# A change to a kernel

A Trainium2 kernel in Tile for eight cores. Each change is traced through the code before it is run; then its result is given, and at the end why.

## The inputs

From the reference program:

~~~python
D_MODEL = 1024
BATCH = 1
SEQ = 512
DEPTH = 2
N_A = DEPTH // 2
N_B = DEPTH - N_A
PLE_DIM = 256
SSM_WIDTH = D_MODEL
SSM_GROUP = 16
SSM_GROUPS = SSM_WIDTH // SSM_GROUP
SSM_STATE = 64
SSM_CHUNK = 128
DT_MIN = 0.001
DT_MAX = 0.1
HEAD_DIM = 64
V_DIM = 2 * HEAD_DIM
N_HEADS = D_MODEL // V_DIM
ATTN_WIDTH = N_HEADS * V_DIM
Q_BLOCK = 128
REL_BUCKETS = 32
REL_MAX_EXACT = REL_BUCKETS // 2
REL_MAX_DIST = 128
EPS = 1e-6
NEG_INF = -1e30
kernel_name = "yoco_s5_diffattn_hybrid"
_drawn_inputs = setup_float32
def setup_float32(seed: int = 0) -> dict:
    key = jax.random.key(0)
    ks = iter(jax.random.split(key, 40))
    def nrm(shape, std):
        return jax.random.normal(next(ks), shape, jnp.float32) * std
    def gain(shape):
        return 1.0 + nrm(shape, 0.02)
    E, G, P, C = SSM_WIDTH, SSM_GROUPS, SSM_STATE, SSM_GROUP
    inp = {}
    inp['x'] = nrm((BATCH, SEQ, D_MODEL), 1.0)
    inp['p'] = nrm((DEPTH, BATCH, SEQ, PLE_DIM), 1.0)
    inp['a_norm_g'] = gain((N_A, D_MODEL))
    inp['a_w_in'] = nrm((N_A, D_MODEL, 2 * E), D_MODEL ** -0.5)
    inp['a_lam_re'] = -0.5 + nrm((N_A, G, P), 0.01)
    inp['a_lam_im'] = jnp.float32(math.pi) * jnp.arange(P, dtype=jnp.float32) + nrm((N_A, G, P), 0.01)
    inp['a_log_dt'] = jax.random.uniform(next(ks), (N_A, G), jnp.float32, math.log(DT_MIN), math.log(DT_MAX))
    inp['a_b_re'] = nrm((N_A, G, P, C), (2 * C) ** -0.5)
    inp['a_b_im'] = nrm((N_A, G, P, C), (2 * C) ** -0.5)
    inp['a_c_re'] = nrm((N_A, G, C, P), 0.5)
    inp['a_c_im'] = nrm((N_A, G, C, P), 0.5)
    inp['a_d'] = nrm((N_A, E), 1.0)
    inp['a_w_glu'] = nrm((N_A, E, 2 * E), E ** -0.5)
    inp['a_w_out'] = nrm((N_A, E, D_MODEL), E ** -0.5)
    inp['kv_norm_g'] = gain((D_MODEL,))
    inp['w_k'] = nrm((D_MODEL, N_HEADS * 2 * HEAD_DIM), D_MODEL ** -0.5)
    inp['w_v'] = nrm((D_MODEL, N_HEADS * V_DIM), D_MODEL ** -0.5)
    inp['k_norm_g'] = gain((HEAD_DIM,))
    inp['b_norm_g'] = gain((N_B, D_MODEL))
    inp['b_w_in'] = nrm((N_B, D_MODEL, N_HEADS * 2 * HEAD_DIM + ATTN_WIDTH), D_MODEL ** -0.5)
    inp['b_q_norm_g'] = gain((N_B, HEAD_DIM))
    inp['b_lam_q1'] = nrm((N_B, HEAD_DIM), 0.1)
    inp['b_lam_k1'] = nrm((N_B, HEAD_DIM), 0.1)
    inp['b_lam_q2'] = nrm((N_B, HEAD_DIM), 0.1)
    inp['b_lam_k2'] = nrm((N_B, HEAD_DIM), 0.1)
    inp['b_subln_g'] = gain((N_B, V_DIM))
    inp['b_w_out'] = nrm((N_B, ATTN_WIDTH, D_MODEL), ATTN_WIDTH ** -0.5)
    inp['rel_bias'] = nrm((REL_BUCKETS, N_HEADS), 0.5)
    inp['ple_w_proj'] = nrm((DEPTH, PLE_DIM, D_MODEL), 0.5 * PLE_DIM ** -0.5)
    inp['ple_w_gate'] = nrm((DEPTH, D_MODEL, D_MODEL), D_MODEL ** -0.5)
    return inp
def setup_float32(seed=0):
    import zlib
    import numpy as np
    out = dict(_drawn_inputs(seed))
    spreads = {}
    factors = {'a_norm_g': 7.872,
     'a_lam_re': 8.0,
     'kv_norm_g': 5.733,
     'k_norm_g': 8.0,
     'b_norm_g': 5.893,
     'b_q_norm_g': 8.0,
     'b_lam_q1': 5.462,
     'b_lam_k1': 8.0,
     'b_subln_g': 8.0}
    for name, (base, spread) in spreads.items():
        noise = np.random.default_rng([zlib.crc32(name.encode()), seed]).standard_normal(out[name].shape)
        drawn = base * np.exp(spread * noise) if base else spread * noise
        out[name] = __import__('jax').numpy.asarray(drawn.astype(out[name].dtype))
    for name, factor in factors.items():
        out[name] = (out[name] * factor).astype(out[name].dtype)
    return out
def setup_inputs():
    return {k: jnp.asarray(v).astype(jnp.bfloat16) for k, v in setup_float32(0).items()}
~~~

## The kernel

This version passes the check below. Parts that the changes do not touch are left out, as marked.

~~~python
import math
import ml_dtypes
import numpy as np
import concourse.bass as bass
import concourse.tile as tile
from concourse import mybir
from concourse.replica_groups import PhysicalAddress, get_dma_mask_from_physical, logical_to_physical_core_id
F32 = mybir.dt.float32
F16 = mybir.dt.float16
BF = mybir.dt.bfloat16
A = mybir.AluOpType
AF = mybir.ActivationFunctionType
AX = mybir.AxisListType
GROUPS = [list(range(8))]
EPS = 1e-6
LAM_INIT = 0.8 - 0.6 * math.exp(-0.3)
TWO_PI = 6.283185
def input_shard_spec():
    s = ("core_a", "core_b", "hbm")
    return {
        "x": (None, s, None),
        "p": (None, None, s, None),
# ... lines 23 to 34 left out
def _bucket(rel):
    n = max(rel, 0)
    if n < 16:
        return n
    nf = np.float32(n)
    v = np.log(nf / np.float32(16)) / np.float32(math.log(128 / 16)) * np.float32(16)
    return min(16 + int(np.float32(v)), 31)
# ... lines 42 to 57 left out
def kernel(tc, ins, outs):
    nc = tc.nc
    out = outs[0]
    V, S, G, PE, SP = nc.vector, nc.scalar, nc.gpsimd, nc.tensor, nc.sync
# ... lines 62 to 67 left out
    with ExitStack() as es:
# ... lines 69 to 72 left out
        dr = es.enter_context(tc.tile_pool(name="dr", bufs=1, space=bass.MemoryType.DRAM))
        es.enter_context(nc.allow_non_contiguous_dma(reason="small parameter layouts"))
        es.enter_context(nc.allow_low_precision(reason="fp16 activations"))
        def bank(name, shape=None, dt=F32):
            return ps.tile(shape or [128, 512], dt, name=name, tag="b")
        ET = mybir.EngineType
# ... lines 79 to 82 left out
        AG = dict(repeat="R p f -> S p R f")
        A2A = dict(rearrange="R p S f -> S p R f")
        def open_(dsts, stream):
            cm = tc.collective(replica_groups=GROUPS, shared_outs=dsts, sems=len(dsts), stream=stream)
            return cm, cm.__enter__(), dsts
        def push(opened, first, srcs, **kw):
            cm, cc, dsts = opened
            these = list(zip(dsts[first:], srcs, cc.sems[first:]))
            incs = [cc.remote_dma_broadcast_einops(d, s_, remote_sem=rs, **kw) for d, s_, rs in these]
            for (d, _, rs), inc in zip(these, incs):
                cc.wait_inc(rs, inc, acquire=[d])
        def send_(opened, srcs, between=None, **kw):
            cm, cc, dsts = opened
            incs = []
            for d, s_, rs in zip(dsts, srcs, cc.sems):
                if len(incs) == 2 and between:
                    between()
                incs.append(cc.remote_dma_broadcast_einops(d, s_, remote_sem=rs, **kw))
            for d, rs, inc in zip(dsts, cc.sems, incs):
                cc.wait_inc(rs, inc, acquire=[d])
            cm.__exit__(None, None, None)
        xt0 = sb.tile([128, 4, 8, 2, 64], F16, name="xt0")
        yallt = sb.tile([128, 4, 8, 128], F16, name="yallt")
        yall = [yallt[:, h] for h in range(4)]
        y2a = sb.tile([128, 8, 64], F16, name="y2a")
        xallt = sb.tile([128, 4, 8, 2, 64], F16, name="xallt")
        xall = [xallt[:, i] for i in range(4)]
        stall = sb.tile([128, 8, 2, 64], F16, name="stall")
        o2a = sb.tile([128, 8, 64], F16, name="o2a")
        V1 = sb.tile([16, 128], BF, name="V1")
        ldt = sb.tile([4, 2], BF, name="ldt")
        cst = sb.tile([128, 73], F32, name="cst")
        bt = sb.tile([128, 2, 4, 16], BF, name="bt")
        ct_n = sb.tile([128, 2, 64], BF, name="ct_n")
        xo = sb.tile([64, 1024], BF, name="xo")
        idb = sb.tile([128, 128], BF, name="idb")
        SP.dma_start(out=xo[:], in_=ins["x"][0])
        S.dma_start(out=idb[:], in_=id_d[:, :])
        SP.dma_start(out=V1[0:4, :], in_=ins["a_lam_re"][0].rearrange("(q g) p -> q (g p)", g=2))
        SP.dma_start(out=V1[4:8, :], in_=ins["a_lam_im"][0].rearrange("(q g) p -> q (g p)", g=2))
        S.dma_start(out=V1[8:16, :], in_=ins["a_norm_g"][0].rearrange("(k p) -> k p", p=128))
        wproj = sb.tile([128, 2, 2, 1024], BF, name="wproj")
        wpr = ins["ple_w_proj"][0].rearrange("(k p) n -> p k n", p=128)
        S.dma_start(out=wproj[:, 0, 0], in_=wpr[:, 0])
        G.dma_start(out=ldt[:], in_=ins["a_log_dt"][0, :].rearrange("(q g) -> q g", g=2))
        G.dma_start(out=cst[:], in_=cst_d[:, :])
        c0 = open_([xt0[:, h].rearrange("p r k t -> p r (k t)") for h in range(4)], "c0")
        pid = SP.partition_id()
        wuz = sb.tile([128, 8, 2, 128], BF, name="wuz", tag="wa")
# ... lines 132 to 138 left out
        V2 = sb.tile([19, 128], BF, name="V2")
        rb = sb.tile([33, 1], BF, name="rb")
        lv = sb.tile([1, 4, 64], BF, name="lv")
        V.memset(rb[:], -1e30)
        two = lambda ap: ap.unsqueeze(1).to_broadcast([1, 2, 64])
        dcol = sb.tile([128, 1], BF, name="dcol")
        dcf = sb.tile([128, 1], F32, name="dcf")
        SP.dma_start(out=dcol[:], in_=ins["a_d"][0, :].rearrange("(p o) -> p o", o=1))
        dum = sb.tile([128, 1], F32, name="dum")
        V.memset(dum[:], 1.0)
        dum2 = sb.tile([128, 1], F32, name="dum2")
        def preload(f):
            S.activation(dum2[:], dum[:], f)
        preload(AF.Exp)
        W = sb.tile([128, 2, 9, 2, 16, 4], F16, name="W")
        KB = sb.tile([128, 8, 128], F16, name="KB")
        XW = sb.tile([128, 2, 8, 4, 2, 16], F16, name="XW")
        id16 = sb.tile([128, 128], F16, name="id16")
        ones = sb.tile([128, 128], BF, name="ones")
        bones = sb.tile([128, 128], BF, name="bones")
        k64 = sb.tile([1, 128], BF, name="k64")
# ... lines 160 to 162 left out
        wm = sb.tile([128, 512], BF, name="wm")
# ... lines 164 to 166 left out
        mgc = sb.tile([128, 2], F32, name="mgc")
# ... lines 168 to 171 left out
        S4 = [psS.tile([128, 512], F32, name=f"S4{i}", tag=f"S4{i}") for i in range(4)]
        def warm(n, b=0):
            for _ in range(n):
                PE.matmul(S4[b][:], lhsT=ones[:], rhs=wm[:], start=True, stop=True)
        ncst = cst[:, 0:9]
        mcst = cst[:, 9:73]
        ssx = sb.tile([64, 1], F32, name="ssx")
        rsx = sb.tile([64, 1], F32, name="rsx")
        junk = rot.tile([128, 1024], BF, name="junk", tag="big")
        xn = sb.tile([64, 1024], F16, name="xn")
        ldw = sb.tile([4, 2, 64], BF, name="ldw")
# ... lines 183 to 189 left out
        pv = sb.tile([128, 20], F32, name="pv")
# ... lines 191 to 193 left out
        dt_ = sb.tile([128, 4], F32, name="dt_")
        S.activation(dt_[:], ld, AF.Exp)
        aa = sb.tile([128, 4], F32, name="aa")
        th = sb.tile([128, 4], F32, name="th")
        na = sb.tile([128, 9, 4], F32, name="na")
        mg = sb.tile([128, 9, 4], F32, name="mg")
        MAGIC = 12582912.0
        angS = sb.tile([128, 2, 36], F32, name="angS")
        rndS = sb.tile([128, 2, 36], F32, name="rndS")
# ... lines 203 to 205 left out
        hvx = sb.tile([64, 1], F32, name="hvx")
        ntx = sb.tile([64, 1], F32, name="ntx")
# ... lines 208 to 222 left out
        scS = sb.tile([128, 2, 36], F32, name="scS")
        S.activation(scS[:], angS[:], AF.Sin, scale=TWO_PI)
        t8 = sb.tile([128, 4], F32, name="t8")
        t8r = sb.tile([128, 4], F32, name="t8r")
# ... lines 227 to 229 left out
        ang = sb.tile([128, 2, 256], F32, name="ang")
        rnd = sb.tile([128, 2, 256], F32, name="rnd")
# ... lines 232 to 238 left out
        fm = sb.tile([128, 8, 4], F32, name="fm")
# ... lines 240 to 246 left out
        pw = sb.tile([128, 2, 36], F32, name="pw")
# ... lines 248 to 252 left out
        pws = sb.tile([128, 3, 9, 4], F16, name="pws")
        xh0 = [sb.tile([128, 4, 64], F16, name=f"xh0{h}") for h in range(2)]
# ... lines 255 to 275 left out
        R = sb.tile([128, 4, 2, 64], F32, name="R")
        def rot_setup():
            G.tensor_copy(
                R[:].rearrange("p q r k -> p q (r k)"),
                mg[:, 8].unsqueeze(2).to_broadcast([128, 4, 128]),
            )
            G.memset(R[:, :, :, 0:1], 0.0)
            G.tensor_tensor(ang[:, 0], ang[:, 0], rnd[:, 0], A.subtract)
# ... lines 284 to 288 left out
        wg = sb.tile([128, 8, 2, 128], BF, name="wg")
        pt = sb.tile([64, 2, 256], BF, name="pt")
        wout = sb.tile([128, 8, 1024], BF, name="wout", tag="wo")
        wgate = sb.tile([128, 8, 1024], BF, name="wgate", tag="wgt")
        wkv = sb.tile([128, 8, 2, 128], BF, name="wkv")
        wqz = sb.tile([128, 8, 2, 128], BF, name="wqz")
        oh = sb.tile([33, 640], BF, name="oh")
        sel = sb.tile([16, 512], BF, name="sel")
# ... lines 297 to 312 left out
        sc = sb.tile([128, 3, 4, 64], F16, name="sc")
# ... lines 314 to 318 left out
        CP = sb.tile([128, 2, 16, 4], BF, name="CP")
# ... lines 320 to 325 left out
        S.activation(ang[:, 1], ang[:, 0], AF.Abs)
        S.activation(scf[:, 0], ang[:, 0], AF.Sin, scale=TWO_PI)
        S.activation(scf[:, 1], ang[:, 1], AF.Sin, scale=-TWO_PI, bias=mgc[:, 0:1])
        S.activation(scf[:, 2], ang[:, 0], AF.Sin, scale=-TWO_PI)
        gg = sb.tile([128, 7, 8, 4], F32, name="gg")
        b8 = lambda ap: ap.unsqueeze(1).to_broadcast([128, 8, 4])
# ... lines 332 to 338 left out
        TX = sb.tile([128, 4, 8, 4, 16], F16, name="TX")
        def cprod(eng, dst, coef, mat, n):
            eng.tensor_tensor(
                dst,
                coef.unsqueeze(3).to_broadcast([128, n, 4, 16]),
                mat.unsqueeze(1).to_broadcast([128, n, 4, 16]),
                A.mult,
            )
        def cadd(eng, dst, T, r):
            for g2 in range(2):
                pr = slice(64 * g2, 64 * g2 + 64)
                eng.tensor_tensor(
                    dst[pr, r, :, :, g2].rearrange("p n q c -> p (n q) c"),
                    T[pr, 2 * r].rearrange("p n q c -> p (n q) c"),
                    T[pr, 2 * r + 1].rearrange("p n q c -> p (n q) c"),
                    A.add,
                )
        XS = sb.tile([128, 2, 8, 128], F16, name="XS")
        def xs_transpose(xp, r, n0, n1):
            for n in range(n0, n1):
                PE.transpose(xp[:, n - n0], XW[:, r, n].rearrange("p q g c -> p (q g c)"), id16[:])
        def wprod(eng, dst, coef, mat):
            eng.tensor_tensor(
                dst,
                coef.unsqueeze(2).to_broadcast([128, 9, 16, 4]),
                mat.unsqueeze(1).to_broadcast([128, 9, 16, 4]),
                A.mult,
            )
        def wadd(eng, r):
            for g2 in range(2):
                pr = slice(64 * g2, 64 * g2 + 64)
                eng.tensor_tensor(
                    W[pr, r, :, g2].rearrange("p n c q -> p n (c q)"),
                    TW[pr, 2 * r].rearrange("p n c q -> p n (c q)"),
                    TW[pr, 2 * r + 1].rearrange("p n c q -> p n (c q)"),
                    A.add,
                )
        TW = sb.tile([128, 4, 9, 16, 4], F16, name="TW", tag="wb")
# ... lines 377 to 387 left out
        def pu_part(k0, k1):
            for k in range(k0, k1):
                PE.matmul(pu[:], lhsT=wuz[:, k, 0], rhs=xt0[:, k // 2, :, k % 2], start=k == 0, stop=k == 7)
        u = sb.tile([128, 8, 64], F16, name="u")
# ... lines 392 to 405 left out
        did = sb.tile([128, 128], F16, name="did")
# ... lines 407 to 419 left out
        Sv = sb.tile([128, 4, 2, 64], F16, name="Sv")
        for q in range(4):
            S.copy(Sv[:, q].rearrange("p r k -> p (r k)"), S4[q][:, 0:128])
        P1 = sb.tile([128, 4, 2, 64], F16, name="P1")
        P2 = sb.tile([128, 4, 2, 64], F16, name="P2")
        gt = sb.tile([128, 4, 2, 64], F16, name="gt")
        H = sb.tile([128, 4, 2, 64], F16, name="H")
        Q1 = sb.tile([128, 4, 2, 64], F16, name="Q1")
        Q2 = sb.tile([128, 4, 2, 64], F16, name="Q2")
        def hv(t_, h):
            return t_[:, 2 * h : 2 * h + 2]
        def fl(t_, h):
            return hv(t_, h).rearrange("p q r k -> p (q r k)")
        def rotate(d1, d2, src, h, e2, e1):
            sch = sc[:, :, 2 * h : 2 * h + 2]
            ea, eb = e2 if isinstance(e2, tuple) else (e2, e2)
            ea.tensor_tensor(hv(d2, h)[:, :, 0], hv(src, h)[:, :, 1], sch[:, 0], A.mult)
            eb.tensor_tensor(hv(d2, h)[:, :, 1], hv(src, h)[:, :, 0], sch[:, 2], A.mult)
            e1.tensor_tensor(
                hv(d1, h), hv(src, h), sch[:, 1].unsqueeze(2).to_broadcast([128, 2, 2, 64]), A.mult
            )
# ... lines 441 to 446 left out
        G.dma_start(out=oh[:], in_=oh_d[:, :])
        G.dma_start(out=rb[0:32, :], in_=ins["rel_bias"][:, :])
# ... lines 449 to 455 left out
        def pz_part(k0, k1):
            for k in range(k0, k1):
                PE.matmul(pz[:], lhsT=wuz[:, k, 1], rhs=xt0[:, k // 2, :, k % 2], start=k == 0, stop=k == 7)
# ... lines 459 to 479 left out
        tz = sb.tile([128, 512], F32, name="tz", tag="f2a")
        S.activation(tz[:], pz[:], AF.Tanh, scale=0.5)
        yp = bank("yp", [128, 8, 64])
        for tau in range(8):
# ... lines 484 to 499 left out
        y = [sb.tile([128, 128], F16, name=f"y{h}") for h in range(4)]
# ... lines 501 to 509 left out
        def gate_part(k0, k1, i):
            for k in range(k0, k1):
                SP.dma_start(out=half(wgate, k, k + 1, i)[:, 0], in_=half(wgt_r, k, k + 1, i)[:, 0])
        gate_part(3, 4, 0)
        zz = sb.tile([128, 512], F32, name="zz", tag="f2b")
        V.scalar_tensor_tensor(zz[:], tz[:], 1.0, pz[:], A.add, A.mult)
        def transpose_own(dst, src, n, ident, dt, scale=1.0):
            tp = bank("tpo", [128, n, 64], dt)
            for k in range(n):
                PE.transpose(tp[:, k], src[:, k * 128 : (k + 1) * 128], ident[0:64, 0:64])
            S.mul(dst, tp[:], scale)
        xoT = sb.tile([128, 8, 64], BF, name="xoT")
        transpose_own(xoT[:], xo[:], 8, idb, BF)
        pTt = []
        for l in range(2):
            pT = sb.tile([128, 2, 64], BF, name=f"pT{l}")
            transpose_own(pT[:], pt[:, l], 2, idb, BF, scale=1.0 - 0.5 * l)
            pTt.append(pT)
        pp = sb.tile([128, 8, 64], F16, name="pp")
        ppt = [sb.tile([128, 512], F16, name=f"ppt{l}") for l in range(2)]
        def ple_proj(l):
            pps = bank("pps", [128, 8, 64])
            for c in range(8):
                for k in range(2):
                    PE.matmul(
                        pps[:, c],
                        lhsT=wproj[:, l, k, c * 128 : (c + 1) * 128],
                        rhs=pTt[l][:, k],
                        start=k == 0,
                        stop=k == 1,
                    )
            S.mul(pp[:], pps[:], 0.5)
        def ple_tok(l, o_):
            for k in range(2):
                for a in range(2):
                    PE.matmul(
                        o_[64 * a : 64 * a + 64, :], lhsT=pTt[l][:, k],
                        rhs=wproj[:, l, k, 512 * a : 512 * a + 512], start=k == 0, stop=k == 1,
                    )
            S.mul(ppt[l][:], o_, 0.5 + 0.5 * l)
        warm(3)
        scr = dr.tile([128 * 640], BF, name="scr")
        TB = sb.tile([128, 512], BF, name="TB")
        skew = scr[127 : 127 + 128 * 639].rearrange("(p f) -> p f", f=639)[:, 0:512]
        y2 = sb.tile([128, 8, 64], F16, name="y2")
        y2f = y2[:].rearrange("p s f -> p (s f)")
        for h in range(4):
# ... lines 557 to 562 left out
            tb = rot.tile([128, 128], F32, name="tb")
            S.activation(tb[:], pgb[:], AF.Tanh, scale=0.5)
            ts_ = slice(128 * h, 128 * h + 128)
            V.scalar_tensor_tensor(tb[:], tb[:], 1.0, zz[:, ts_], A.add, A.mult)
# ... lines 567 to 573 left out
        pv2 = sb.tile([128, 19], F32, name="pv2")
# ... lines 575 to 577 left out
        line = sb.tile([128, 640], BF, name="line")
# ... lines 579 to 590 left out
        lp2 = sb.tile([1, 2, 64], F32, name="lp2")
        V.tensor_tensor(lp2[:], lv[:, 0::2], lv[:, 1::2], A.mult)
        lse = sb.tile([1, 2], F32, name="lse")
        onef = sb.tile([1, 128], F32, name="onef")
        V.memset(onef[:], 1.0)
        epsf = sb.tile([1, 1], F32, name="epsf")
        V.memset(epsf[:], 1024.0 * EPS)
        V.reduce_sum(lse[:], lp2[:], axis=AX.X)
        gsub = sb.tile([128, 1], F32, name="gsub")
        V.tensor_scalar(gsub[:], g_sub, 0.5 * (1.0 - LAM_INIT), None, A.mult)
        gq8 = sb.tile([128, 1], F32, name="gq8")
# ... lines 602 to 610 left out
        wkvf = sb.tile([128, 8, 2, 128], F16, name="wkvf")
        wqzf = sb.tile([128, 8, 2, 128], F16, name="wqzf", tag="wb")
        def square64(sq, xs, h):
            S.activation(sq[:, 4 * h : 4 * h + 4], xs, AF.Square)
        def sumsq64(sp_, sq, h):
            for c in range(4 * h, 4 * h + 4):
                PE.matmul(sp_[:], lhsT=ones[:], rhs=sq[:, c], start=c == 0, stop=c == 7)
        def meansq64(sp_, name):
            ms = sb.tile([128, 64], F32, name=name + "ms")
            V.tensor_scalar(ms[:], sp_[:], 1.0 / 1024, EPS, A.mult, A.add)
            return ms
        def mm64(o_, w, act, c0, c1):
            for c in range(c0, c1):
                for k in range(8):
                    PE.matmul(
                        o_[:, c - c0],
                        lhsT=w[:, k, c * 128 : (c + 1) * 128],
                        rhs=act[:, k],
                        start=False,
                        stop=k == 7,
                        skip_group_check=True,
                    )
        def layer_tail(res, wo, act, wgt, name, middle):
            x1 = sb.tile([128, 8, 64], F16, name=name + "x1", tag="tx1")
            sq = sb.tile([128, 8, 64], BF, name=name + "sq1", tag="tsq")
# ... lines 636 to 645 left out
            def sums(h):
                for c in range(4 * h, 4 * h + 4):
                    for a in range(2):
                        PE.matmul(
                            nss[64 * a : 64 * a + 64], lhsT=sq[:, c], rhs=ones[:, 0:1], start=name == "A" and c == 0, stop=c == 7,
                            skip_group_check=True,
                        )
            sums(0)
            pg = [bank(name + f"pg{i}", [128, 256]) for i in range(2)]
            def gate(k0, k1, i):
                for k in range(k0, k1):
                    for a in range(2):
                        PE.matmul(
                            pg[i][64 * a : 64 * a + 64], lhsT=x1[:, k],
                            rhs=wgt[:, k, 512 * a + 256 * i : 512 * a + 256 * i + 256],
                            start=k == 0, stop=k == 7,
                        )
# ... lines 663 to 674 left out
            hv_, rs, nt_ = (sb.tile([128, 1], F32, name=name + nm) for nm in ("hv", "rs", "nt"))
            ms, mul, magic = nss, 4.0 / 1024, 1597463007.0 + 4 * 2**23
            if name == "A":
                ms, mul, magic = sb.tile([128, 1], F32, name=name + "ms"), 1.0, 1597463007.0
# ... lines 679 to 684 left out
            ths = [rot.tile([128, 256], F16, name=name + "th", tag="tth") for _ in range(2)]
            for i in range(2):
                S.activation(ths[i][:], pg[i][:], AF.Tanh, scale=rs[:])
            return ths
        def gated(l, th, i):
            V.tensor_tensor(th[:], th[:], ppt[l][:, 256 * i : 256 * i + 256], A.mult)
        x2a = sb.tile([128, 2, 2, 2, 64], F16, name="x2a")
        x2t = [x2a[:, i].rearrange("p c a t -> p (c a) t") for i in range(2)]
        kt = lambda k: 4 * (k % 2) + k // 2
        xp = sb.tile([128, 8, 64], F16, name="xp", tag="txp")
        def res_a(po, h):
            PE.matmul(
                po[:].rearrange("p c t -> p (c t)"), lhsT=idb[:],
                rhs=xoT[:, 4 * h : 4 * h + 4].rearrange("p c t -> p (c t)"), start=True, stop=False, skip_group_check=True,
            )
        def res_b(po, h):
            for i in range(2):
                PE.matmul(
                    po[:, 2 * i : 2 * i + 2], lhsT=id16[:], rhs=x2a[:, i, :, h], start=i == 0, stop=False,
                    skip_group_check=True,
                )
# ... lines 706 to 722 left out
        def fold(eng, dst, src, g, i, h):
            kv = lambda t: t.rearrange("p (a h c) i n -> p h a c i n", a=2, h=2)[:, h, :, :, i]
            eng.tensor_tensor(
                kv(dst[:]), kv(src[:]),
                g.rearrange("p (a h c) -> p h a c", a=2, h=2)[:, h].unsqueeze(3).to_broadcast([128, 2, 2, 128]),
                A.mult,
            )
        warm(2)
        sq2 = sb.tile([128, 8, 64], BF, name="sq2", tag="tsq")
# ... lines 732 to 740 left out
        iv2 = sb.tile([128, 64], F32, name="iv2")
        st = sb.tile([128, 2, 64], F16, name="st")
# ... lines 743 to 756 left out
        nl1 = sb.tile([1, 1], F32, name="nl1")
        onesf = sb.tile([1, 128], F32, name="onesf")
        V.memset(onesf[:], 1.0)
        nlam = sb.tile([128, 1], F32, name="nlam")
        e2c = sb.tile([1, 512], BF, name="e2c")
        V.tensor_copy(e2c[:].rearrange("o (r t) -> o r t", r=8), e2row)
        order = [kt(k) for k in range(8)]
        def fold_k(dst, src, g, ks):
            for k in ks:
                G.tensor_scalar(dst[:, k, 1], src[:, k, 1], g[:, k : k + 1], None, A.mult)
        fold_k(wkvf, wkv, g_kv, order[0:5])
        wout2 = sb.tile([128, 8, 1024], BF, name="wout2", tag="wo")
        wgate2 = sb.tile([128, 8, 1024], BF, name="wgate2", tag="wgt")
        SP.dma_start(out=wout2[:], in_=ins["b_w_out"][0].rearrange("(k p) n -> p k n", p=128))
        SP.dma_start(out=wproj[:, 1], in_=ins["ple_w_proj"][1].rearrange("(k p) n -> p k n", p=128))
        SP.dma_start(out=wgate2[:], in_=ins["ple_w_gate"][1].rearrange("(k p) n -> p k n", p=128))
        o2 = sb.tile([128, 8, 64], F16, name="o2")
        o2f = o2[:].rearrange("p s f -> p (s f)")
        stt, scr_ps = {}, {}
        lo, hi, al = slice(0, 256), slice(256, 512), slice(0, 512)
        pk, pq = bank("pk"), bank("pq")
        sqs = [sb.tile([128, 512], BF, name=nm + "sq") for nm in "kq"]
        raw = [sb.tile([128, 512], F32, name=nm + "raw", tag=t) for nm, t in (("k", "f2a"), ("q", "f2b"))]
        for h in range(4):
            for i, (o_, w) in enumerate(((pk, wkvf), (pq, wqzf))):
                for k in range(2):
                    PE.matmul(
                        o_[:], lhsT=w[:, kt(2 * h + k), 0], rhs=xall[h][:, :, k],
                        start=h + k == 0, stop=h == 3 and k == 1,
                    )
                if h == 3:
                    S.activation(sqs[i][:], o_[:], AF.Square)
        def proj(o_, w, k0, k1):
            for k in range(k0, k1):
                PE.matmul(o_[:], lhsT=w[:, kt(k), 1], rhs=xall[k // 2][:, :, k % 2], start=k == 0, stop=k == 7)
        kqss = bank("kqss", [128, 20])
        for t in range(4):
            PE.matmul(
                kqss[:, 4 * t : 4 * t + 4], lhsT=e2c[:, 128 * t : 128 * t + 128], rhs=k64[:, 0:4], start=t == 0,
                stop=False, skip_group_check=True,
            )
        def kq_sums(i):
            for t in range(4):
                PE.matmul(
                    kqss[:, 4 * t + 2 * i : 4 * t + 2 * i + 2], lhsT=sqs[i][:, 128 * t : 128 * t + 128],
                    rhs=bones[:, 0:128:64], start=False, stop=True, skip_group_check=True,
                )
        ivn = [sb.tile([128, 8], F32, name=f"ivn{i}") for i in range(2)]
        rn = [sb.tile([128, 8], F32, name=f"rn{i}") for i in range(2)]
        rhl = [sb.tile([128, 2, 8], BF, name=f"rhl{i}") for i in range(2)]
        rTs = [sb.tile([16, 128], BF, name=f"rTs{i}") for i in range(2)]
        kT = sb.tile([128, 512], F16, name="kT")
        qT = sb.tile([128, 512], F16, name="qT")
        rT = bank("rT", [16, 2, 128], BF)
        pvt = bank("pvt")
        vT = sb.tile([128, 8, 64], F16, name="vT")
        def rnorm_inv(i):
            V.reciprocal(
                ivn[i][:].rearrange("p (t c) -> p t c", t=4),
                kqss[:, 0:16].rearrange("p (t i c) -> p t i c", t=4, i=2)[:, :, i],
            )
            S.activation(rhl[i][:, 0], ivn[i][:], AF.Sqrt, scale=64.0)
            S.activation(rn[i][:], ivn[i][:], AF.Sqrt, scale=64.0)
        def rnorm_low(i):
            V.tensor_tensor(rhl[i][:, 1], rn[i][:], rhl[i][:, 0], A.subtract)
        def rspread(i):
            PE.transpose(rT[:, i], rhl[i][:].rearrange("p h n -> p (h n)"), idb[:])
            V.tensor_copy(rTs[i][:], rT[:, i])
        def rrows(i):
            for t in range(4):
                PE.matmul(
                    S4[2 + i][:, 128 * t : 128 * t + 128],
                    lhsT=sel[:, 128 * t : 128 * t + 128], rhs=rTs[i][:], start=True, stop=True,
                )
        def score_bias(St, b):
            for c in range(2):
                PE.matmul(
                    St[c], lhsT=idb[:], rhs=TB[:, 384 - 128 * b : 512], start=b > 0, stop=False,
                    skip_group_check=True,
                )
        St3 = [S4[c][:] for c in range(2)]
        St2 = [S4[2 + c][:, 0:384] for c in range(2)]
        kq_sums(0)
        rnorm_inv(0)
        V.tensor_scalar(raw[0][:, lo], pk[:, lo], g_k, None, A.mult)
        warm(1)
        S.mul(raw[0][:, hi], pk[:, hi], g_k)
        kq_sums(1)
        rnorm_inv(1)
        S.mul(raw[1][:], pq[:], gq8[:])
        S.activation(lse[:], lse[:], AF.Exp)
        warm(1, 3)
        score_bias(St3, 3)
        rnorm_low(0)
        rspread(0)
        rnorm_low(1)
        proj(pvt, wkvf, 0, 1)
        rspread(1)
        rrows(0)
        rrows(1)
        proj(pvt, wkvf, 1, 4)
        V.tensor_tensor(kT[:], raw[0][:], S4[2][:], A.mult)
        for hs in (hi, lo):
            V.tensor_tensor(qT[:, hs], raw[1][:, hs], S4[3][:, hs], A.mult)
        V.scalar_tensor_tensor(nl1[:], lse[:, 1:2], -LAM_INIT, lse[:, 0:1], A.add, A.subtract)
        fold_k(wkvf, wkv, g_kv, order[5:8])
        for k in order[0:4]:
            S.mul(wqzf[:, k, 1], wqz[:, k, 1], g_b[:, k : k + 1])
        fold_k(wqzf, wqz, g_b, order[4:8])
        def scores(St, b):
            n = 128 * (b + 1)
            qs = slice(128 * b, 128 * b + 128)
            for c in range(2):
                d_ = slice(64 * c, 64 * c + 64)
                PE.matmul(St[c], lhsT=qT[d_, qs], rhs=kT[d_, 0:n], start=False, stop=True, skip_group_check=True)
            scr_ps[b] = St
        scores(St3, 3)
        nlp = kqss[:, 16:17]
        PE.matmul(nlp, lhsT=onesf[:], rhs=nl1[:], start=True, stop=True)
        score_bias(St2, 2)
        scores(St2, 2)
        pvb = bank("pvb")
        pv_ = pvb[:].bitcast(F16)[:, 0:512].rearrange("p (t d) -> p t d", t=4)
        vv = sb.tile([128, 4, 128], F16, name="vv")
        z_ = sb.tile([128, 8, 64], F32, name="z_")
        zf = z_[:].rearrange("p r t -> p (r t)")
        e_ = sb.tile([128, 512], F32, name="e_", tag="f2c")
        zz2 = sb.tile([128, 512], F32, name="zz2")
        SM = sb.tile([128, 4, 2], F32, name="SM")
        RR = sb.tile([128, 4, 2], F32, name="RR")
        rat = sb.tile([128, 4], F32, name="rat")
        SSO = sb.tile([128, 6, 4], F32, name="SSO")
        def exps(b):
            n = 128 * (b + 1)
            nm, St = stt[b], scr_ps[b]
            E = sb.tile([128, 2, n], F16, name=f"E{b}")
            for c in range(2):
                S.activation(
                    E[:, c], St[c], AF.Exp, bias=nm[:, c : c + 1], accum_out=SM[:, b, c : c + 1]
                )
            stt[b] = E
        dg = [sb.tile([128, 128], BF, name=f"dg{b}") for b in range(4)]
        tps = {}
        def first_term(b):
            E = stt[b]
            tps[b] = S4[0 if b % 2 else 1][:].rearrange("p (k q) -> p k q", k=4)
            for kb in range(b + 1):
                PE.matmul(
                    tps[b][:, kb], lhsT=E[:, 0, 128 * kb : 128 * kb + 128], rhs=id16[:], start=kb == 0, stop=False,
                    skip_group_check=True,
                )
        def second_term(b):
            E = stt[b]
            V.tensor_tensor(rat[:, b : b + 1], SM[:, b, 0:1], nlam[:], A.mult)
            V.reciprocal(RR[:, b, 1:2], SM[:, b, 1:2])
            V.tensor_scalar(dg[b][:], idb[:], RR[:, b, 1:2], rat[:, b : b + 1], A.mult, A.mult)
            for kb in range(b + 1):
                PE.matmul(
                    tps[b][:, kb], lhsT=E[:, 1, 128 * kb : 128 * kb + 128], rhs=dg[b][:], start=False, stop=True,
                    skip_group_check=True,
                )
        def pt_copy(b, copy):
            stt[b] = rot.tile([128, 4, 128], BF, name="PT")
            copy(stt[b][:, 0 : b + 1], tps[b][:, 0 : b + 1])
        def pv_mm(b):
            for kb in range(b + 1):
                PE.matmul(op[b], lhsT=stt[b][:, kb], rhs=vv[:, kb], start=kb == 0, stop=kb == b)
        def squares(b):
            sq = rot.tile([128, 128], BF, name="osq")
            S.activation(sq[:], op[b], AF.Square, accum_out=SSO[:, 0, b : b + 1])
        s1 = bank("s1")
        pz2 = bank("pz2")
        St1 = [s1[:, 0:256], pvb[:, 256:512]]
        St0 = [S4[2 + c][:, 384:512] for c in range(2)]
        op = {3: S4[3][:, 0:128], 2: pvb[:, 256:384], 1: S4[2][:, 0:128], 0: s1[:, 0:128]}
        score_bias(St1, 1)
        scores(St1, 1)
        proj(pvt, wkvf, 4, 8)
        def max_part(b, c):
            if c == 0:
                stt[b] = sb.tile([128, 2], F32, name=f"nm{b}")
            V.tensor_reduce(stt[b][:, c : c + 1], scr_ps[b][c], axis=AX.X, op=A.max, negate=True)
        max_part(3, 0)
        V.tensor_copy(nlam[:], nlp[:])
        max_part(3, 1)
        exps(3)
        max_part(2, 0)
        max_part(2, 1)
        exps(2)
        max_part(1, 0)
        max_part(1, 1)
        exps(1)
        first_term(3)
        score_bias(St0, 0)
        scores(St0, 0)
        second_term(3)
        proj(pz2, wqzf, 0, 4)
        max_part(0, 0)
        max_part(0, 1)
        exps(0)
        first_term(2)
        second_term(2)
        V.tensor_tensor(vT[:], pvt[:].rearrange("p (r t) -> p r t", r=8), r2all, A.mult)
        for t in range(4):
            PE.transpose(pv_[:, t], vT[:, 2 * t : 2 * t + 2].rearrange("p r t -> p (r t)"), id16[:])
        proj(pz2, wqzf, 4, 8)
        pt_copy(3, V.tensor_copy)
        S.copy(vv[:], pv_)
        first_term(1)
        second_term(1)
        pt_copy(2, S.copy)
        first_term(0)
        second_term(0)
        V.tensor_tensor(z_[:], pz2[:].rearrange("p (r t) -> p r t", r=8), r2all, A.mult)
        S.activation(e_[:], zf, AF.Tanh, scale=0.5)
        pv_mm(3)
        pv_mm(2)
        squares(3)
        squares(2)
        pt_copy(1, V.tensor_copy)
        pt_copy(0, V.tensor_copy)
        V.scalar_tensor_tensor(zz2[:], e_[:], 1.0, zf, A.add, A.mult)
        pv_mm(1)
        pv_mm(0)
        squares(1)
        squares(0)
        ss_, el, l0, r_, hs_, ns_ = (SSO[:, i] for i in range(6))
        V.tensor_copy(l0, SM[:, :, 0])
        V.scalar_tensor_tensor(el, l0, EPS, l0, A.mult, A.mult)
        tpf = S4[1][:]
        ple_tok(1, tpf)
        warm(5)
        V.scalar_tensor_tensor(l0, ss_, 1.0 / 128, el, A.mult, A.add)
        V.tensor_scalar(r_.bitcast(I32), l0.bitcast(I32), -0.5, 1597463007.0, A.mult, A.add)
        V.tensor_scalar(hs_, l0, -0.5, None, A.mult)
        for _ in range(2):
            V.tensor_tensor(ns_, r_, r_, A.mult)
            V.tensor_tensor(ns_, ns_, hs_, A.mult)
            V.scalar_tensor_tensor(r_, ns_, 1.5, r_, A.add, A.mult)
        on = sb.tile([128, 4, 128], F16, name="on")
        for b in (0, 1, 2, 3):
            if b % 2:
                S.mul(on[:, b], op[b], r_[:, b : b + 1])
            else:
                V.tensor_scalar(on[:, b], op[b], r_[:, b : b + 1], None, A.mult)
        oT = [bank(f"oT{h}", [128, 2, 128], F16) for h in range(2)]
        for b in range(4):
            PE.transpose(oT[b // 2][:, b % 2], on[:, b], id16[:])
        for h in range(2):
            qs = slice(256 * h, 256 * h + 256)
            V.scalar_tensor_tensor(
                o2f[:, qs], oT[h][:].rearrange("p b q -> p (b q)"), gsub[:], zz2[:, qs], A.mult, A.mult
            )
        send_(c4, [o2[:]], **A2A)
        warm(5)
        fallt = sb.tile([128, 2, 8, 256], BF, name="fallt", tag="wa2")
        fall = [fallt[:, i] for i in range(2)]
        parts = [fall[i][64 * a : 64 * a + 64] for i in range(2) for a in range(2)]
        gather = [tc.collective(replica_groups=GROUPS, shared_outs=parts, sems=4, stream="c5")]
        gather.append(gather[0].__enter__())
        xpt = sb.tile([128, 512], F16, name="xpt")
        def flip(x1):
            for c in range(4):
                for a in range(2):
                    PE.matmul(
                        tpf[64 * a : 64 * a + 64, 128 * c : 128 * c + 128], lhsT=x1[:, 4 * a + c], rhs=id16[:],
                        start=False, stop=True, skip_group_check=True,
                    )
        ths = layer_tail(res_b, wout2, o2a, wgate2, "B", flip)
        V.tensor_copy(xpt[:], tpf)
        for i in range(2):
            gated(1, ths[i], i)
            V.tensor_tensor(fall[i][:, 0], ths[i][:], xpt[:, 256 * i : 256 * i + 256], A.add)
        c5 = gather[1]
        for arm in tc.SwitchCoreId([ET.Pool], n=128):
            rank = arm.logical % 8
            first = arm.logical - rank
            chip = [logical_to_physical_core_id(first + r) for r in range(8)]
            to = PhysicalAddress.from_phys(chip[0])
            masks = [get_dma_mask_from_physical(c, chip[0]) for c in chip]
            if rank == 0:
                c5.wait_entry_barrier(synchronizes=parts)
                for f, sem in zip(parts, c5.sems):
                    c5.wait_inc(sem, sum(m.bit_count() for m in masks[1:]), acquire=[f])
            else:
                for f, sem in zip(parts, c5.sems):
                    c5.remote_dma(
                        f[:, rank], f[:, 0], remote_sem=sem,
                        pid=to.pnc, routing_id=to.rid, dma_engine_mask=masks[rank],
                    )
        gather[0].__exit__(None, None, None)
        outr = out[0].rearrange("(r p) d -> p r d", p=64)
        with tc.If(pid == 0):
            for i in range(2):
                for a in range(2):
                    SP.dma_start(
                        out=outr[:, :, 512 * a + 256 * i : 512 * a + 256 * i + 256], in_=fall[i][64 * a : 64 * a + 64]
                    )
~~~

## The check

Each version is built for the chip and then run in the instruction-level simulator with its race detector on. The run must end, and the outputs must be finite and agree with the reference within bounds. A version can fail by a data race, a semaphore race, a deadlock, NaN or inf, wrong values, a read of memory that it has not written, or a refusal by the build. The simulator fills memory that was never written with NaN and refuses most reads of bytes that still belong to an earlier tile. Tile gives a tile its slot at its first write; tiles of one tag take their slots in the order in which the code first writes them, while other ready work may be reordered; a deadlock over slots is found when the kernel is built.

## Change 1, to the kernel above

~~~diff
--- before.py
+++ after.py
@@ -968,18 +968,19 @@
         first_term(0)
         second_term(0)
         V.tensor_tensor(z_[:], pz2[:].rearrange("p (r t) -> p r t", r=8), r2all, A.mult)
-        S.activation(e_[:], zf, AF.Tanh, scale=0.5)
         pv_mm(3)
         pv_mm(2)
         squares(3)
         squares(2)
         pt_copy(1, V.tensor_copy)
         pt_copy(0, V.tensor_copy)
-        V.scalar_tensor_tensor(zz2[:], e_[:], 1.0, zf, A.add, A.mult)
         pv_mm(1)
         pv_mm(0)
         squares(1)
         squares(0)
+        S.activation(e_[:], zf, AF.Tanh, scale=0.5)
+        S.activation(e_[:], e_[:], AF.Copy, bias=1.0)
+        G.tensor_tensor(zz2[:], e_[:], zf, A.mult)
         ss_, el, l0, r_, hs_, ns_ = (SSO[:, i] for i in range(6))
         V.tensor_copy(l0, SM[:, :, 0])
         V.scalar_tensor_tensor(el, l0, EPS, l0, A.mult, A.mult)
~~~

### Trace

1. The diff has one hunk with three edits.
   - `S.activation(e_[:], zf, AF.Tanh, scale=0.5)` moves from before `pv_mm(3)` to after `squares(0)`. It touches `e_` (SBUF, [128, 512] F32, tag "f2c") and `z_` through `zf`.
   - `V.scalar_tensor_tensor(zz2[:], e_[:], 1.0, zf, A.add, A.mult)` is removed.
   - Two lines are added: `S.activation(e_[:], e_[:], AF.Copy, bias=1.0)`, in place on `e_`, and `G.tensor_tensor(zz2[:], e_[:], zf, A.mult)`, which writes `zz2` (SBUF, [128, 512] F32). No PSUM bank, pool tag or shape changes.

2. Values. The old form gives zz2 = (tanh(z/2) + 1)·z. The new chain gives e = tanh(0.5·z), then e = Copy(1·e + 1.0) = e + 1, then zz2 = e·z. ScalarE computes func(scale·in + bias), and the Trainium skill's ScalarE page states that form. Does Copy apply the bias? The activation-table page says ids 4, 128 and 129 get "Prelu / Copy / Reciprocal operand handling", so Copy takes its operands specially. An immediate float bias is the form written here, and it adds no tile. If the bias were dropped, zz2 would be tanh(z/2)·z, which is plainly wrong. The printed general form includes it, and no printed line shows Copy losing it. The arithmetic matches within fp32 rounding.

3. Legality of `bias=1.0`. Other printed activations pass `bias=mgc[:, 0:1]` and `bias=nm[:, c : c + 1]`, both tiles, with Sin and Exp. The skill describes scale and bias as "immediates or [128,1] per-partition pointer operands". The operand is therefore legal as the hardware is described.

4. Legality of the Pool line. `zz2`, `e_` and `z_` are all `sb.tile`, so SBUF; `zf` is `z_[:].rearrange("p r t -> p (r t)")`, [128, 512] F32. GpSimd cannot touch PSUM, and none of these is PSUM. The three shapes are equal. All start at partition 0, so the quadrant rule on two VectorE inputs does not arise.

5. Writers before readers. `z_` is written by `V.tensor_tensor(z_[:], pz2[:]..., r2all, A.mult)`, which stands earlier and is unmoved. `e_` is first written by Tanh, then read and rewritten by Copy, then read by Pool. `zz2` is first written by Pool; its first printed reader is `V.scalar_tensor_tensor(o2f[:, qs], oT[h]..., gsub[:], zz2[:, qs], ...)`, well below. Could any line between the old and new places read `e_` or `zz2`? Those lines are `pv_mm`, `squares`, `pt_copy`: they use `op`, `stt`, `vv`, `SSO`, `tps` and `osq`. None does.

6. In-place Copy on `e_`. Input and output have identical addresses and the same dtype, so each element is read before its own write. Tanh→Copy is a read-after-write on ScalarE; Tile tracks it and generates the semaphore. Copy→Pool crosses engines and Pool→V crosses engines; both are tracked by tile access. The reads of `z_` by S and G have no later writer in the printed code.

7. Slots. `e_` has tag "f2c", and no other printed tile carries it; `raw` uses f2a and f2b, `tz` f2a, `zz` f2b. Could an omitted line use "f2c"? An earlier user would still precede `e_`, and the first write of `e_` moves only past the `pv_mm` calls, pt_copy(1), pt_copy(0) with name-tag "PT" and `squares` with "osq" and "SSO". Those are different tags, so the per-tag order of first writes is unchanged. `zz2` has its own name as tag. Its first write moves later but before its reader. No slot cycle forms: Pool needs S, S needs V's `z_`, and none of them needs `o2f`.

8. Pool neighbours. Printed G work before is `fold_k(...)`, which feeds wkvf and wqzf for `proj`, and so precedes `z_` by dependency. After it come `send_(c4, [o2[:]], **A2A)` and the collective's Pool arm. The send needs `o2`, which needs `zz2` from Pool. In program order the G multiply comes before the send, so a Pool queue issues it first. Could the scheduler place the send ahead? Its source depends on `o2f`, which depends on `zz2`, so that order is excluded.

9. The removed V line gave VectorE a read of `e_` and `zf`; no other line took its wait. PSUM release: `pz2` is read only for `z_`, unchanged. Moving Tanh behind `squares` on ScalarE delays only S work. `S.mul(on[:, b], ...)` for odd b follows and waits on `r_`; no dependence returns to Tanh.

10. Weighing. The riskiest new access is the Pool read of `e_` after the in-place Copy, closed by Tile's tracking of the same tile `e_`. The remaining doubt is the Copy bias as a float; the stated form scale·in + bias covers it. The forecast is that the version passes.

Verdict before the run: it passes the check (chance of passing: 92 in 100).

### Result

The version passed the check.

## Why change 1 passed

A near version was refused by the build:

~~~text
ValueError: I-1247: Engine Pool is invalid for TensorScalarPtr instruction. Must be DVE. A scalar_tensor_tensor runs only on the Vector engine (DVE), and the compiler refuses the program. Use nc.vector.scalar_tensor_tensor
~~~

From that version to this one:

~~~diff
--- before.py
+++ after.py
@@ -980,5 +980,6 @@
         squares(0)
         S.activation(e_[:], zf, AF.Tanh, scale=0.5)
-        G.scalar_tensor_tensor(zz2[:], e_[:], 1.0, zf, A.add, A.mult)
+        S.activation(e_[:], e_[:], AF.Copy, bias=1.0)
+        G.tensor_tensor(zz2[:], e_[:], zf, A.mult)
         ss_, el, l0, r_, hs_, ns_ = (SSO[:, i] for i in range(6))
         V.tensor_copy(l0, SM[:, :, 0])
~~~

The place most easily broken is the Pool instruction that now forms `zz2`. The near version had `G.scalar_tensor_tensor(zz2[:], e_[:], 1.0, zf, A.add, A.mult)`, and the build refused it: "A scalar_tensor_tensor runs only on the Vector engine (DVE)". That rule comes from the message.

This version replaces that one line by two legal ones. `S.activation(e_[:], e_[:], AF.Copy, bias=1.0)` puts the addition of 1 on ScalarE, whose form func(scale * in + bias) the Trainium skill gives on its ScalarE page, with scale and bias as immediates or per-partition pointers. What remains is a plain two-input product, `G.tensor_tensor(zz2[:], e_[:], zf, A.mult)`, the kind of instruction that the kernel already issues on Pool, as in `G.tensor_tensor(ang[:, 0], ang[:, 0], rnd[:, 0], A.subtract)`. All three operands are SBUF tiles, so the ban on GpSimd reaching PSUM does not apply.

The value is unchanged up to rounding: (tanh(z/2) + 1)·z. Tile orders Tanh, Copy, the Pool product and the later read of `zz2` in the `o2f` lines through their accesses to `e_` and `zz2`. No run on a chip is shown.

The trace in hindsight. The forecast was right. Step 4 came nearest to deciding it: it checked that the Pool operands lie in SBUF with equal shapes, though it did not ask which instruction kinds Pool accepts, the rule that the near version met. Step 2 asked whether Copy applies an immediate bias, step 3 judged the operand legal from the skill's description, and step 10 kept it as the remaining doubt; the pass settles that the build accepts it and that the values agree with the reference. Step 7 rested partly on left-out lines for tag "f2c" and reasoned only about order there; the build found no cycle over slots. Step 5 is right that no printed line between the old and new places reads `e_` or `zz2`. Two side remarks are too wide, and neither touches the verdict. Step 8 says that the `fold_k` work on both `wkvf` and `wqzf` precedes `z_` by dependency, but in the printed lines only the `wqzf` folds feed `pz2` and so `z_`; the `wkvf` folds feed `pvt` and `vT`. Step 9 says that moving Tanh delays only ScalarE work, but the Pool product into `zz2` and the VectorE lines that write `o2f` also wait for it, which costs time and not correctness.

To carry over. When an elementwise instruction moves from VectorE to Pool, check the instruction kind as well as the memory of its operands: a scalar_tensor_tensor is refused on Pool, while here a ScalarE Copy with the immediate float bias 1.0 followed by a Pool tensor_tensor with `A.mult` builds and gives the same value up to rounding.
